# Second feed-forward layer: gate/up blocks 4+5 and 7+8 computed as pairs with a seven-product (Strassen-Winograd) scheme, with the weight stream, row sums and buffer budget adapted

A Trainium2 kernel in Tile, reviewed for correctness before it was run.

## The reference

~~~python
import jax, jax.numpy as jnp
from jax import lax
import numpy as np
D_MODEL = 1024
BATCH = 1
SEQ = 256
DEPTH = 1
MIX_WIDTH = D_MODEL
HEAD_DIM = 64
ATTN_WIDTH = MIX_WIDTH // 2
GMLP_WIDTH = MIX_WIDTH - ATTN_WIDTH
N_ATTN_HEADS = ATTN_WIDTH // HEAD_DIM
N_GMLP_HEADS = GMLP_WIDTH // HEAD_DIM
GMLP_HEAD_DIM = GMLP_WIDTH // N_GMLP_HEADS
IN_PROJ_WIDTH = 3 * ATTN_WIDTH + 2 * GMLP_WIDTH
MOBA_BLOCK = 256
MOBA_TOPK = 3
Q_CHUNK = 32
GMLP_CHUNK = 128
D_FF = 2816
ROPE_THETA = 10000.0
NORM_EPS = 1e-6
N_MOD = 9
NEG_INF = -1e30
kernel_name = "hymba_moba_gmlp_macaron_adaln"
def rmsnorm(x, g):
    xf = x.astype(jnp.float32)
    y = xf * lax.rsqrt(jnp.mean(xf * xf, axis=-1, keepdims=True) + NORM_EPS)
    return (y * g.astype(jnp.float32)).astype(x.dtype)
def layernorm(x, g, b):
    xf = x.astype(jnp.float32)
    mu = jnp.mean(xf, axis=-1, keepdims=True)
    var = jnp.mean(jnp.square(xf - mu), axis=-1, keepdims=True)
    y = (xf - mu) * lax.rsqrt(var + NORM_EPS)
    return (y * g.astype(jnp.float32) + b.astype(jnp.float32)).astype(x.dtype)
def modulate(x, shift, scale):
    return x * (1 + scale[:, None, :]) + shift[:, None, :]
def swiglu(x, w_gu, w_down):
    g, u = jnp.split(x @ w_gu, 2, axis=-1)
    return (jax.nn.silu(g) * u) @ w_down
def rope(x, pos):
    half = x.shape[-1] // 2
    inv_freq = ROPE_THETA ** (-jnp.arange(half, dtype=jnp.float32) / half)
    ang = pos[:, None] * inv_freq[None, :]
    cos = jnp.cos(ang)[None, :, None, :]
    sin = jnp.sin(ang)[None, :, None, :]
    xf = x.astype(jnp.float32)
    x1, x2 = xf[..., :half], xf[..., half:]
    return jnp.concatenate([x1 * cos - x2 * sin, x2 * cos + x1 * sin], axis=-1).astype(x.dtype)
def moba_attention(q, k, v):
    B, S, H, dh = q.shape
    n_blk = -(-S // MOBA_BLOCK)
    s_pad = n_blk * MOBA_BLOCK
    k_sel = min(MOBA_TOPK, n_blk)
    pad = ((0, 0), (0, s_pad - S), (0, 0), (0, 0))
    q, k, v = (jnp.pad(t, pad).transpose(0, 2, 1, 3) for t in (q, k, v))
    kb = k.reshape(B, H, n_blk, MOBA_BLOCK, dh)
    vb = v.reshape(B, H, n_blk, MOBA_BLOCK, dh)
    k_mean = jnp.mean(kb.astype(jnp.float32), axis=3)
    n_chunks = s_pad // Q_CHUNK
    q_chunks = q.reshape(B, H, n_chunks, Q_CHUNK, dh).transpose(2, 0, 1, 3, 4)
    scale = dh ** -0.5
    b_idx = jnp.arange(B)[:, None, None, None]
    h_idx = jnp.arange(H)[None, :, None, None]
    blk_ids = jnp.arange(n_blk)
    def one_chunk(args):
        qc, ci = args
        q_pos = ci * Q_CHUNK + jnp.arange(Q_CHUNK)
        own = q_pos[0] // MOBA_BLOCK
        gate = jnp.einsum('bhqd,bhnd->bhqn', qc.astype(jnp.float32), k_mean)
        gate = jnp.where(blk_ids < own, gate, NEG_INF)
        _, top_idx = lax.top_k(gate, k_sel)
        sel_valid = jnp.arange(k_sel) < own
        own_idx = jnp.broadcast_to(own, top_idx.shape[:-1] + (1,)).astype(top_idx.dtype)
        idx = jnp.concatenate([top_idx, own_idx], axis=-1)
        kg = kb[b_idx, h_idx, idx]
        vg = vb[b_idx, h_idx, idx]
        s = jnp.einsum('bhqd,bhqnkd->bhqnk', qc, kg).astype(jnp.float32) * scale
        key_pos = own * MOBA_BLOCK + jnp.arange(MOBA_BLOCK)
        own_mask = key_pos[None, :] <= q_pos[:, None]
        sel_mask = jnp.broadcast_to(sel_valid[None, :, None], (Q_CHUNK, k_sel, MOBA_BLOCK))
        mask = jnp.concatenate([sel_mask, own_mask[:, None, :]], axis=1)
        s = jnp.where(mask, s, NEG_INF)
        p = jax.nn.softmax(s.reshape(B, H, Q_CHUNK, -1), axis=-1).reshape(s.shape)
        return jnp.einsum('bhqnk,bhqnkd->bhqd', p.astype(vg.dtype), vg)
    out = lax.map(one_chunk, (q_chunks, jnp.arange(n_chunks)))
    out = out.transpose(1, 0, 3, 2, 4).reshape(B, s_pad, H, dh)[:, :S]
    return out.reshape(B, S, H * dh)
def gmlp_spatial_gating(u, v, ln_g, ln_b, w_s, b_s):
    B, S, _ = u.shape
    v = layernorm(v, ln_g, ln_b)
    n_c = S // GMLP_CHUNK
    causal = jnp.tril(jnp.ones((GMLP_CHUNK, GMLP_CHUNK), dtype=bool))
    w = jnp.where(causal[None], w_s, 0)
    vc = v.reshape(B, n_c, GMLP_CHUNK, N_GMLP_HEADS, GMLP_HEAD_DIM)
    mixed = jnp.einsum('hts,bnshd->bnthd', w, vc) + b_s.T[None, None, :, :, None]
    return u * mixed.reshape(B, S, GMLP_WIDTH)
def setup_inputs(seed: int = 0) -> dict:
    key = jax.random.key(seed)
    ks = jax.random.split(key, 20)
    f32 = jnp.float32
    nrm = lambda k, shape, s: jax.random.normal(k, shape, f32) * s
    L, D = DEPTH, D_MODEL
    return {
        "x": nrm(ks[0], (BATCH, SEQ, D), 1.0),
        "c": nrm(ks[1], (BATCH, D), 1.0),
        "w_ada": nrm(ks[2], (L, D, N_MOD * D), 0.5 * D ** -0.5),
        "b_ada": nrm(ks[3], (L, N_MOD * D), 0.01),
        "norm_ffn1": 1.0 + nrm(ks[4], (L, D), 0.01),
        "w_ffn1_gu": nrm(ks[5], (L, D, 2 * D_FF), D ** -0.5),
        "w_ffn1_down": nrm(ks[6], (L, D_FF, D), D_FF ** -0.5),
        "norm_mix": 1.0 + nrm(ks[7], (L, D), 0.01),
        "w_in": nrm(ks[8], (L, D, IN_PROJ_WIDTH), D ** -0.5),
        "gmlp_ln_g": 1.0 + nrm(ks[9], (L, GMLP_WIDTH), 0.01),
        "gmlp_ln_b": nrm(ks[10], (L, GMLP_WIDTH), 0.01),
        "gmlp_w_s": nrm(ks[11], (L, N_GMLP_HEADS, GMLP_CHUNK, GMLP_CHUNK), GMLP_CHUNK ** -0.5),
        "gmlp_b_s": 1.0 + nrm(ks[12], (L, N_GMLP_HEADS, GMLP_CHUNK), 0.01),
        "g_attn_out": 1.0 + nrm(ks[13], (L, ATTN_WIDTH), 0.01),
        "g_gmlp_out": 1.0 + nrm(ks[14], (L, GMLP_WIDTH), 0.01),
        "w_out": nrm(ks[15], (L, MIX_WIDTH, D), MIX_WIDTH ** -0.5),
        "norm_ffn2": 1.0 + nrm(ks[16], (L, D), 0.01),
        "w_ffn2_gu": nrm(ks[17], (L, D, 2 * D_FF), D ** -0.5),
        "w_ffn2_down": nrm(ks[18], (L, D_FF, D), D_FF ** -0.5),
        "norm_final": 1.0 + nrm(ks[19], (D,), 0.01),
    }
def reference(x, c, w_ada, b_ada, norm_ffn1, w_ffn1_gu, w_ffn1_down, norm_mix, w_in,
              gmlp_ln_g, gmlp_ln_b, gmlp_w_s, gmlp_b_s, g_attn_out, g_gmlp_out, w_out,
              norm_ffn2, w_ffn2_gu, w_ffn2_down, norm_final):
    B, S, D = x.shape
    pos = jnp.arange(S, dtype=jnp.float32)
    c_act = jax.nn.silu(c)
    h = x
    for l in range(DEPTH):
        mod = c_act @ w_ada[l] + b_ada[l]
        (sh1, sc1, gt1, sh2, sc2, gt2, sh3, sc3, gt3) = jnp.split(mod, N_MOD, axis=-1)
        y = modulate(rmsnorm(h, norm_ffn1[l]), sh1, sc1)
        h = h + 0.5 * gt1[:, None, :] * swiglu(y, w_ffn1_gu[l], w_ffn1_down[l])
        y = modulate(rmsnorm(h, norm_mix[l]), sh2, sc2)
        proj = y @ w_in[l]
        q, k, v, gu, gv = jnp.split(
            proj, np.cumsum([ATTN_WIDTH, ATTN_WIDTH, ATTN_WIDTH, GMLP_WIDTH]).tolist(), axis=-1)
        q = rope(q.reshape(B, S, N_ATTN_HEADS, HEAD_DIM), pos)
        k = rope(k.reshape(B, S, N_ATTN_HEADS, HEAD_DIM), pos)
        v = v.reshape(B, S, N_ATTN_HEADS, HEAD_DIM)
        attn_out = moba_attention(q, k, v)
        gmlp_out = gmlp_spatial_gating(jax.nn.gelu(gu), jax.nn.gelu(gv), gmlp_ln_g[l],
                                       gmlp_ln_b[l], gmlp_w_s[l], gmlp_b_s[l])
        merged = jnp.concatenate([rmsnorm(attn_out, g_attn_out[l]),
                                  rmsnorm(gmlp_out, g_gmlp_out[l])], axis=-1)
        h = h + gt2[:, None, :] * (merged @ w_out[l])
        y = modulate(rmsnorm(h, norm_ffn2[l]), sh3, sc3)
        h = h + 0.5 * gt3[:, None, :] * swiglu(y, w_ffn2_gu[l], w_ffn2_down[l])
    return rmsnorm(h, norm_final)
_first_inputs = setup_inputs
def setup_inputs(seed=0):
    import zlib
    import numpy as np
    out = dict(_first_inputs(seed))
    spreads = {}
    factors = {'b_ada': 4.248,
     'norm_ffn1': 8.0,
     'norm_mix': 8.0,
     'gmlp_ln_g': 8.0,
     'gmlp_ln_b': 8.0,
     'gmlp_b_s': 8.0,
     'g_attn_out': 8.0,
     'g_gmlp_out': 8.0,
     'norm_ffn2': 8.0,
     'norm_final': 5.68}
    for name, (base, spread) in spreads.items():
        noise = np.random.default_rng([zlib.crc32(name.encode()), seed]).standard_normal(out[name].shape)
        drawn = base * np.exp(spread * noise) if base else spread * noise
        out[name] = __import__('jax').numpy.asarray(drawn.astype(out[name].dtype))
    for name, factor in factors.items():
        out[name] = (out[name] * factor).astype(out[name].dtype)
    return out
_narrow_inputs = setup_inputs
def setup_inputs(seed=0):
    out = dict(_narrow_inputs(seed))
    wider = {'gmlp_ln_g': 12.0,
     'gmlp_ln_b': 12.0,
     'gmlp_b_s': 12.0,
     'g_attn_out': 12.0,
     'g_gmlp_out': 12.0,
     'norm_ffn2': 6.98,
     'norm_final': 6.66}
    for name, times in wider.items():
        mean = out[name].mean()
        out[name] = (mean + times * (out[name] - mean)).astype(out[name].dtype)
    return out
_drawn_inputs = setup_inputs
def setup_inputs(seed=0):
    import zlib
    import numpy as np
    out = dict(_drawn_inputs(seed))
    spreads = {}
    factors = {'gmlp_ln_g': 3.041, 'gmlp_ln_b': 2.921}
    for name, (base, spread) in spreads.items():
        noise = np.random.default_rng([zlib.crc32(name.encode()), seed]).standard_normal(out[name].shape)
        drawn = base * np.exp(spread * noise) if base else spread * noise
        out[name] = __import__('jax').numpy.asarray(drawn.astype(out[name].dtype))
    for name, factor in factors.items():
        out[name] = (out[name] * factor).astype(out[name].dtype)
    return out
~~~

## The kernel before

This version passed the check below.

Parts that the change does not touch are left out, as marked.

~~~python
from contextlib import ExitStack
import concourse.bass as bass
import concourse.tile as tile
from concourse import mybir
from concourse.masks import make_identity
from concourse._compat import with_exitstack
F32 = mybir.dt.float32
F32R = mybir.dt.float32r
AF = mybir.ActivationFunctionType
ALU = mybir.AluOpType
AX = mybir.AxisListType
P = 128
D = 1024
S = 256
NT = S // P
KT = D // P
FF = 2816
NB = FF // 256
NH = 8
DH = 64
EPS = 1e-6
NEG = -1e30
NFIRST = 4
FW = NFIRST * 256
UNITS = 22
WBUFS = 10
RBUFS = 8
HOLD = 3
AHEAD = 4
LEAD = 1
GAP = 3
DOWNS = {4: (0, 1), 5: (2, 3), 6: (4,), 7: (5,), 8: (6,), 9: (7,)}
FORDER = (2, 3, 0, 1)
OPEN = """
e.1.0 e.0.0 d.0.0 d.0.1 s.0.v e.1.1 e.0.1 d.1.0 s.1.v e.1.2 x.0.0.1.a b x.0.1.3.a a.1.0 x.1.0.1.a a.0.0 e.0.2 p p p p
p p p p p p p p p p p p p p p p p p t.0 x.1.1.3.a c.1.0 c.0.0 t.1 g.0.0.0.1.a d.1.1 t.2 G.0.0.0.1 y.0 t.3 p p p p p
q.1.v l.0 m.0.0.0 g.0.0.1.1.a q.0.a G.0.0.1.1 q.3.a q.2.v g.0.1.0.1.a m.0.0.1 d.2.0 g.0.1.1.1.a G.0.1.0.1 G.0.1.1.1
m.0.1.0 a.1.1 e.1.3 g.1.0.0.1.a m.0.1.1 g.1.0.1.1.a a.0.1 e.0.3 c.1.1 c.0.1 d.2.1 G.1.0.0.1 y.1 l.1 G.1.0.1.1 m.1.0.0
g.1.1.0.1.a a.1.2 d.3.0 g.1.1.1.1.a m.1.0.1 G.1.1.0.1 g.2.0.0.2.a e.1.4 G.1.1.1.1 a.0.2 m.1.1.0 e.0.4 c.1.2 c.0.2
m.1.1.1 d.3.1 G.2.0.0.2 y.2 l.2 d.4.0 a.1.3 g.2.1.0.2.a m.2.0.0 G.2.1.0.2 e.1.5 g.3.0.0.2.a m.2.0.1 a.0.3 e.0.5
m.2.1.0 c.1.3 c.0.3 d.4.1 G.3.0.0.2 y.3 m.2.1.1 l.3 d.5.0 a.1.4 g.3.1.0.2.a m.3.0.0 G.3.1.0.2 e.1.6 m.3.0.1
g.4.0.0.2.a a.0.4 e.0.6 m.3.1.0 c.1.4 c.0.4 d.5.1 G.4.0.0.2 y.4 m.3.1.1 l.4 d.6.0 a.1.5 m.4.0.0 g.4.1.0.2.a G.4.1.0.2
e.1.7 m.4.0.1 g.5.0.0.2.a a.0.5 e.0.7 m.4.1.0 c.1.5 c.0.5 d.6.1 G.5.0.0.2 y.5 m.4.1.1 l.5 d.7.0 a.1.6 m.5.0.0
g.5.1.0.2.a G.5.1.0.2 d.7.1 m.5.0.1 g.6.0.0.2.a a.0.6 m.5.1.0 c.1.6 c.0.6 G.6.0.0.2 y.6 m.5.1.1 l.6 a.1.7 m.6.0.0
g.6.1.0.2.a G.6.1.0.2 m.6.0.1 g.7.0.0.2.a a.0.7 m.6.1.0 g.7.1.0.2.a c.1.7 c.0.7 G.7.0.0.2 y.7 m.6.1.1 l.7 z k u
G.7.1.0.2 m.7.0.0 w.0 w.1 m.7.0.1 A.0.0 A.0.1 w.2 m.7.1.0 A.1.0 m.7.1.1 A.1.1 w.3
"""
MIX = """
# ... lines 49 to 53 left out
P.1.v.1 w sc.1.1 P.1.gv.2 sc.1.0 sc.1.3 mx.1.1 w w mx.1.3 sc.1.2 w mx.1.0 f mx.1.2 P.0.gv.3 P.0.gv.1 ex.0.1 vt.1
ex.1.0 pt.0.3 f pt.0.1 f ex.1.1 f w f P.1.gv.1 f ex.1.3 w ex.1.2 w P.0.gv.0 P.0.gv.2 gv.0 P.0.gu.1 P.1.gv.3
pv.0.3 gs.0 pt.0.2 P.1.gv.0 pv.0.1 gv.1 pt.0.0 gn.0 w gs.1 pv.0.2 pt.1.0 P.1.gu.0 P.0.gu.0 P.1.gu.2 pv.0.0 as.0
pt.1.1 pt.1.2 gn.1 P.1.gu.1 aq.0 P.0.gu.2 w f P.0.gu.3 pv.1.1 pt.1.3 gu.0 an.0 pv.1.0 f mt.0.0 P.1.gu.3 f pv.1.2
pv.1.3 f gu.1 f ga.0 ml.0.0 as.1 w aq.1 ga.1 gb.0 wo.0.1.0 gq.0 an.1 wo.0.1.1 gb.1 gq.1 wo.0.0.1 mt.0.1 gw.0 w f
mt.1.0 ml.1.0 gw.1 f w wo.0.0.0 w wo.0.3.0 f mt.1.1 wo.0.2.0 w wo.0.2.1 wo.0.3.1 ml.0.1 ml.1.1 f R.f.0.0 R.f.0.1
f S.f.0 f f Z.f.0.0 f wo.1.1.0 wo.1.3.0 wo.1.0.0 wo.1.2.0 Z.f.0.1 wo.1.3.1 Y.f.0.0 wo.1.2.1 Y.f.0.1 wo.1.0.1
# ... lines 61 to 77 left out
def _vector_cost(name, out, args):
    return 0.06 + _columns(args[0] if name == "tensor_reduce" else out) / 960
def _tensor_cost(name, out, args):
    if name == "transpose":
        return 0.107
    return _columns(out) / 2400 * (1 if args[1].dtype == F32R else 4)
@with_exitstack
def tile_decoder_layer(ctx: ExitStack, tc, i, out):
    nc = tc.nc
    vec, ten = Paced(nc.vector, _vector_cost), Paced(nc.tensor, _tensor_cost)
    wp = ctx.enter_context(tc.tile_pool(name="wp", bufs=WBUFS))
    const = ctx.enter_context(tc.tile_pool(name="const", bufs=1))
    sm = ctx.enter_context(tc.tile_pool(name="sm", bufs=4))
    opening = ExitStack()
    op = opening.enter_context(tc.tile_pool(name="opening", bufs=4))
    ps_acc = ctx.enter_context(tc.tile_pool(name="ps_acc", bufs=4, space=bass.MemoryType.PSUM))
    ps_mm = ctx.enter_context(tc.tile_pool(name="ps_mm", bufs=2, space=bass.MemoryType.PSUM))
    ps_tr = ctx.enter_context(tc.tile_pool(name="ps_tr", bufs=2, space=bass.MemoryType.PSUM))
    def row_bcast(ap, n):
        return bass.AP(tensor=ap.tensor, offset=ap.offset, ap=[[0, P], [1, n]])
    def unit(name, shape, dtype=F32):
        return units[0].tile(shape, dtype, tag="u", name=name)
    units = []
    def open_units():
        opening.close()
        units.append(ctx.enter_context(tc.tile_pool(name="u2", bufs=UNITS)))
    def psa(name):
        return ps_acc.tile([P, 512], F32, tag="acc", name=name)
    def psm(name):
        return ps_mm.tile([P, 512], F32, tag="mm", name=name)
    def pst(name):
        return ps_tr.tile([P, 512], F32, tag="tr", name=name)
    def tsl(t):
        return slice(t * P, (t + 1) * P)
    def nsl(n):
        return slice(n * 512, (n + 1) * 512)
    c_one = const.tile([1, D], F32, name="c_one")
    cols = const.tile([P, 88], F32, name="cols")
    h = [const.tile([P, D], F32, name=f"h{t}") for t in range(NT)]
    nc.scalar.dma_start(cols, i["cols"])
    nc.sync.dma_start(c_one, i["c"])
    for t in range(NT):
        nc.sync.dma_start(h[t], i["x"][0, tsl(t), :])
    c_col, b_sh, b_sc, n_w = cols[:, 0:8], {}, {}, {}
    for x, comp in enumerate((0, 3, 6)):
        b_sh[comp] = cols[:, 8 + x * 24:16 + x * 24]
        b_sc[comp + 1] = cols[:, 16 + x * 24:24 + x * 24]
        n_w[comp + 1] = cols[:, 24 + x * 24:32 + x * 24]
    bs_col = cols[:, 80:88]
    ones = const.tile([1, P], F32, name="ones")
    vec.memset(ones, 1.0)
    mhalf = const.tile([P, 1], F32, name="mhalf")
    vec.memset(mhalf, -0.5)
    warm = const.tile([1, P], F32, name="warm")
    nc.scalar.activation(warm, ones, AF.Silu)
    c_row = const.tile([P, D], F32, name="c_row")
    for n in range(2):
        p = pst(f"pc{n}")
        ten.matmul(p, ones, c_one[:, nsl(n)], start=True, stop=True)
        nc.scalar.activation(c_row[:, nsl(n)], p, AF.Silu)
    ident = const.tile([P, P], F32, name="ident")
    make_identity(nc, ident)
    onesr = const.tile([P, P], F32R, name="onesr")
    vec.tensor_scalar(onesr, ident, 0.0, 1.0, op0=ALU.mult, op1=ALU.add)
    identr = const.tile([P, P], F32R, name="identr")
    vec.tensor_copy(identr, ident)
    maskr = const.tile([P, 2, P], F32R, name="maskr")
    def make_mask():
        mask = op.tile([P, P], F32, name="mask", bufs=1)
        nc.gpsimd.memset(mask, 0.0)
        nc.gpsimd.affine_select(out=mask, in_=mask, pattern=[[-1, P]], base=0,
                                channel_multiplier=1, compare_op=ALU.is_ge, fill=NEG)
        vec.tensor_scalar(maskr[:, 0, :], mask, 0.0, None, op0=ALU.mult)
        vec.tensor_copy(maskr[:, 1, :], mask)
    weights, fill = [], []
    ready, unused, live = {}, set(), set()
    keep, fill_at, auto = [0], [0.0], [False]
    def add_weight(key, srcs, shape, n=1024):
        def run():
            nm = "_".join(str(x) for x in key)
            raw = wp.tile([P, 1024], F32, tag="raw", name=f"raw_{nm}", bufs=RBUFS)
            wh = wp.tile([P, 1024], F32R, tag="wh", name=f"wh_{nm}")
            wl = wp.tile([P, 1024], F32R, tag="wl", name=f"wl_{nm}")
            for view, src in srcs(raw[:, :n]):
                nc.sync.dma_start(view, src)
            nc.scalar.activation(wh[:, :n], raw[:, :n], AF.Copy)
            vec.tensor_tensor(wl[:, :n], raw[:, :n], wh[:, :n].bitcast(F32), op=ALU.subtract)
            ready[key] = (shape(wh[:, :n]), shape(wl[:, :n]))
            unused.add(key)
            live.add(key)
        weights.append((key, run))
    def gu_item(tag, w, b, kq):
        def srcs(raw):
            yield raw, w[b, kq]
        add_weight((tag, b, kq), srcs, lambda t: t.rearrange("p (k n) -> p k n", k=2))
    def cols_item(tag, w, c, kq):
        def srcs(raw):
            yield raw, w[c, kq]
        add_weight((tag, kq), srcs, lambda t: t.rearrange("p (k n) -> p k n", k=2))
    def rows_item(tag, w, b, k):
        def srcs(raw):
            r0 = b * 256 + k * P
            yield raw, w[r0:r0 + P, :]
        add_weight((tag, b, k), srcs, lambda t: t)
    adaacc, adahl, adarow = {}, {}, {}
    spare = [pst]
    GATES = (2, 5, 8)
    def ada_item(comp, k):
        def run():
            raw = wp.tile([P, 1024], F32, tag="raw", bufs=RBUFS, name=f"ada{comp}_{k}")
            if comp in GATES:
                if k == 0:
                    adaacc[comp] = const.tile([P, D], F32, tag="acc", name=f"acc{comp}", bufs=1)
                    nc.gpsimd.memset(adaacc[comp], 0.0)
                    nc.gpsimd.dma_start(adaacc[comp][0:1, :], i["b_ada"][0:1, comp * D:(comp + 1) * D])
                acc = adaacc[comp]
                nc.sync.dma_start(raw, i["w_gate"][GATES.index(comp), tsl(k), :])
                vec.scalar_tensor_tensor(acc, raw, c_col[:, k:k + 1], acc, op0=ALU.mult, op1=ALU.add)
            else:
                nc.sync.dma_start(raw, i["w_shsc"][COMPS.index(comp), tsl(k), :])
                ada_sum(comp, k, raw)
        fill.append((("ada", comp, k), run))
    def ada_sum(comp, k, raw):
        if comp not in adaacc:
            adaacc[comp] = sm.tile([P, KT], F32, tag="adasum", name=f"sum{comp}")
        vec.scalar_tensor_tensor(raw, raw, 1.0, c_row, op0=ALU.mult, op1=ALU.mult,
                                 accum_out=adaacc[comp][:, k:k + 1])
    COMPS = (0, 1, 3, 4, 6, 7)
    def ada_split(comp):
        def run():
            adahl[comp] = []
            for n in range(2):
                ah = unit(f"acch{comp}_{n}", [P, 512], F32R)
                al = unit(f"accl{comp}_{n}", [P, 512], F32R)
                nc.scalar.activation(ah, adaacc[comp][:, nsl(n)], AF.Copy)
                vec.tensor_tensor(al, adaacc[comp][:, nsl(n)], ah.bitcast(F32), op=ALU.subtract)
                adahl[comp].append((ah, al))
        fill.append((("adas", comp), run))
    def ada_row(comp, mul):
        def run():
            r = const.tile([P, D], F32, tag="adarow", name=f"ada_row{comp}", bufs=2)
            for n in range(2):
                ah, al = adahl[comp][n]
                p = spare[0](f"pada{comp}_{n}")
                ten.matmul(p, onesr, ah, start=True, stop=False)
                ten.matmul(p, onesr, al, start=False, stop=True)
                nc.scalar.activation(r[:, nsl(n)], p, AF.Copy, scale=mul)
            adarow[comp] = r
        fill.append((("adar", comp), run))
    adacol = {}
    def ada_col(comp, ks=slice(0, KT)):
        if comp not in adacol:
            adacol[comp] = sm.tile([P, KT], F32, tag="adacol", name=f"ada_col{comp}")
        r = adacol[comp][:, ks]
        if comp in b_sh:
            vec.tensor_tensor(r, adaacc[comp][:, ks], b_sh[comp][:, ks], op=ALU.add)
        elif ks.stop - ks.start == 1:
            vec.scalar_tensor_tensor(r, adaacc[comp][:, ks], b_sc[comp][:, ks], n_w[comp][:, ks],
                                     op0=ALU.add, op1=ALU.mult)
        else:
            vec.tensor_tensor(r, adaacc[comp][:, ks], b_sc[comp][:, ks], op=ALU.add)
            vec.tensor_tensor(r, r, n_w[comp][:, ks], op=ALU.mult)
    nrow = {}
    def norm_row(name, ap):
        def run():
            nrow[name] = [unit(f"{name}{n}", [P, 512]) for n in range(2)]
            for n in range(2):
                nc.sync.dma_start(nrow[name][n], row_bcast(ap[nsl(n)], 512))
        fill.append((("row", name), run))
    def upto(items, key):
        while any(k == key for k, _ in items):
            items.pop(0)[1]()
    def done(key):
        live.discard(key)
    def need(key):
        if key not in ready:
            upto(weights, key)
        unused.discard(key)
        return ready[key]
    def tick():
        vec.t = max(vec.t, ten.t)
        while auto[0] and vec.t < ten.t + LEAD:
            if not fillers(1):
                return
    def fillers(n):
        for _ in range(n):
            w = weights and len(live) < WBUFS
            f = len(fill) > keep[0] and ten.t >= fill_at[0]
            if w and (len(unused) < AHEAD or not f):
                weights.pop(0)[1]()
            elif f:
                if fill[0][0][0] == "ada":
                    fill_at[0] = max(fill_at[0], ten.t) + GAP
                fill.pop(0)[1]()
            else:
                return False
        return True
    def rstd_of(parts, name):
        v = sm.tile([P, 1], F32, tag="var", name=f"v_{name}")
        r = sm.tile([P, 1], F32, tag="rstd", name=f"r_{name}")
        if len(parts) == 2:
            vec.tensor_scalar(v, parts[0], parts[1], EPS, op0=ALU.add, op1=ALU.add)
        else:
            (nc.gpsimd if units else vec).tensor_scalar(v, parts[0], EPS, None, op0=ALU.add)
        nc.gpsimd.tensor_tensor(r, v, mhalf, op=ALU.pow)
        return r
    def mean_sq(x, n, name, junk=None):
        ss = sm.tile([P, 1], F32, tag="ss", name=f"ss_{name}", bufs=6)
        if junk is None:
            junk = unit(f"j_{name}", [P, 512])
        nc.scalar.activation(junk, x, AF.Square, scale=float(n) ** -0.5, accum_out=ss)
        return ss
    yh = const.tile([P, KT, S], F32R, name="yh")
    yl = const.tile([P, KT, S], F32R, name="yl")
    def transposed(src, name):
        p = pst(f"tr_{name}")
        for k in range(4):
            ten.transpose(p[:, tsl(k)], src[:, tsl(k)], ident)
        return p
    def split_into(p, dh, dl):
        pv = p.rearrange("p (k n) -> p k n", k=4)
        nc.scalar.activation(dh, pv, AF.Copy)
        vec.tensor_tensor(dl, pv, dh.bitcast(F32), op=ALU.subtract)
    def mm3(ps, lh, ll, wh, wl, first, last):
        ten.matmul(ps, lh, wh, start=first, stop=False)
        ten.matmul(ps, ll, wh, start=False, stop=False)
        ten.matmul(ps, lh, wl, start=False, stop=last)
        tick()
    def mm3w(bank, c, wh, wl, mh, ml, first, last):
        o = bank[:, c, :]
        ten.matmul(o, wh, mh, start=first and c == 0, stop=False, skip_group_check=True)
        ten.matmul(o, wh, ml, start=False, stop=False, skip_group_check=True)
        ten.matmul(o, wl, mh, start=False, stop=last and c == 1, skip_group_check=True)
        tick()
    def mm3w_all(banks, wh, wl, mh, ml, first, last):
        for x, (w, m) in enumerate(((wh, mh), (wl, mh), (wh, ml))):
            for c in range(2):
                for q, bank in enumerate(banks):
                    cs = slice((q * 2 + c) * P, (q * 2 + c + 1) * P)
                    ten.matmul(bank[:, c, :], w[:, cs], m, start=first and x == 0 and c == 0,
                               stop=last and x == 2 and c == 1, skip_group_check=True)
            tick()
    def k_part(ps, t, kq, key, first=None, last=None):
        wh, wl = need(key + (kq,))
        for k in range(2):
            kk = kq * 2 + k
            mm3(ps, yh[:, kk, tsl(t)], yl[:, kk, tsl(t)], wh[:, k, :], wl[:, k, :],
                kk == 0 if first is None else first and k == 0, kk == KT - 1 if last is None else last and k == 1)
    def out_rows(po, t, lh, ll, w, first, last):
        wh, wl = w
        ops = []
        for n in range(2):
            for a, x, st, sp in ((lh, wh, first, False), (lh, wl, False, False), (ll, wh, False, last)):
                ops.append(lambda n=n, a=a, x=x, st=st, sp=sp: ten.matmul(
                    po[t][n], a, x[:, nsl(n)], start=st, stop=sp))
        return ops
    def run(ops, n=None):
        for _ in range(len(ops) if n is None else min(n, len(ops))):
            ops.pop(0)()
            tick()
    class Ffn:
        def __init__(self, name):
            self.name = name
            self.a, self.pa = {}, {}
            self.po = None
        def act_t(self, b, t, ps):
            sg = unit(f"sg_{self.name}{b}{t}", [P, 256])
            a = unit(f"a_{self.name}{b}{t}", [P, 256])
            nc.scalar.activation(sg, ps[:, 0:256], AF.Silu)
            vec.tensor_tensor(a, sg, ps[:, 256:512], op=ALU.mult)
            self.pa.setdefault(b, {})[t] = a
        def act(self, b, g, u):
            sg = unit(f"sg_{self.name}{b}", [P, 2, S])
            a = unit(f"a_{self.name}{b}", [P, 2, S])
            nc.scalar.activation(sg, g, AF.Silu)
            vec.tensor_tensor(a, sg, u, op=ALU.mult)
            self.pa[b] = a
        def turn(self, b):
            pv = self.pa[b]
            if isinstance(pv, dict):
                pv = pst(f"pa_{self.name}{b}").rearrange("p (k n) -> p k n", k=2)
                for t in range(NT):
                    for k in range(2):
                        ten.transpose(pv[:, k, tsl(t)], self.pa[b][t][:, tsl(k)], ident)
            ah = unit(f"ah_{self.name}{b}", [P, 2, S], F32R)
            al = unit(f"al_{self.name}{b}", [P, 2, S], F32R)
            nc.scalar.activation(ah, pv, AF.Copy)
            vec.tensor_tensor(al, pv, ah.bitcast(F32), op=ALU.subtract)
            self.a[b] = (ah, al)
        def gate_up(self, b, turns=()):
            get, spare[0] = (psm, pst) if b % 2 == 0 else (pst, psm)
            banks = [get(f"p{q}{self.name}{b}").rearrange("p (c n) -> p c n", c=2) for q in "gu"]
            turns = list(turns)
            for kq in range(4):
                wh, wl = need(("gu" + self.name, b, kq))
                for k in range(2):
                    kk = kq * 2 + k
                    for q in range(2):
                        for c in range(2):
                            cs = slice(q * 256 + c * P, q * 256 + c * P + P)
                            mm3w(banks[q], c, wh[:, k, cs], wl[:, k, cs], yh[:, kk, :], yl[:, kk, :], kk == 0, kk == KT - 1)
                    if turns and kq:
                        self.turn(turns.pop(0))
                done(("gu" + self.name, b, kq))
            self.act(b, *banks)
            spare[0] = pst
            assert not turns
        def down_ops(self, b, k, t, last=None):
            if self.po is None:
                self.po = [[psa(f"po{self.name}{t}{n}") for n in range(2)] for t in range(NT)]
            ah, al = self.a[b]
            return out_rows(self.po, t, ah[:, k, tsl(t)], al[:, k, tsl(t)], need(("d" + self.name, b, k)),
                            b == 0 and k == 0, (b == NB - 1 and k == 1) if last is None else last)
        def down(self, b, ts=range(NT), free=True):
            for k in range(2):
                for t in ts:
                    run(self.down_ops(b, k, t))
                if free:
                    done(("d" + self.name, b, k))
    class Chain:
        def __init__(self, t, name):
            self.t, self.name = t, name
            self.parts, self.z = [], {}
        def residual(self, n, po, gt):
            t = self.t
            s = nsl(n)
            tmp = unit(f"res_{self.name}{t}{n}", [P, 512])
            vec.tensor_tensor(tmp, po[t][n], gt[:, s], op=ALU.mult)
            vec.tensor_tensor(h[t][:, s], h[t][:, s], tmp, op=ALU.add)
            self.parts.append(mean_sq(h[t][:, s], D, f"{self.name}{t}{n}"))
        def rstd(self):
            self.r = rstd_of(self.parts, f"{self.name}{self.t}")
        def scaled(self, n):
            z = self.z[n] = unit(f"z_{self.name}{self.t}{n}", [P, 512])
            if n == 0:
                vec.tensor_scalar(z, h[self.t][:, nsl(n)], self.r, None, op0=ALU.mult)
            else:
                nc.scalar.activation(z, h[self.t][:, nsl(n)], AF.Copy, scale=self.r)
        def turn(self, n, scol, shcol):
            p = transposed(self.z[n], f"{self.name}{self.t}{n}")
            y = unit(f"y_{self.name}{self.t}{n}", [P, 4, P])
            for k in range(4):
                kk = n * 4 + k
                sc, sh = scol[:, kk:kk + 1], shcol[:, kk:kk + 1]
                nc.scalar.activation(y[:, k, :], p[:, tsl(k)], AF.Identity, scale=sc, bias=sh)
            ks = slice(n * 4, n * 4 + 4)
            dh, dl = yh[:, ks, tsl(self.t)], yl[:, ks, tsl(self.t)]
            nc.scalar.activation(dh, y, AF.Copy)
            vec.tensor_tensor(dl, y, dh.bitcast(F32), op=ALU.subtract)
    gu1, d1, w_in, w_out = i["gu1"], i["w_ffn1_down"][0], i["w_in"], i["w_out"][0]
    gu2, d2 = i["gu2"], i["w_ffn2_down"][0]
    def gu_plan(tag, b):
        return [(tag, b, kq) for kq in range(4)]
    def row_plan(tag, bs):
        return [(tag, b, k) for b in bs for k in range(2)]
    plan = []
    for b in range(NFIRST, NB):
        plan += gu_plan("gu1", b)
        plan += row_plan("d1", DOWNS.get(b, ()))
    plan += row_plan("d1", range(NB - HOLD, NB))
    def put_comp(comp, mul=None):
        for k in range(KT):
            ada_item(comp, k)
            if k == 5 and late:
                ada_row(*late.pop())
        if mul:
            ada_split(comp)
            late.append((comp, mul))
        else:
            fill.append((("adac", comp), lambda: ada_col(comp)))
    def put(e):
        if e[0] == "gu1":
            gu_item("gu1", gu1, e[1], e[2])
        elif e[0] == "gu2":
            gu_item("gu2", gu2, e[1], e[2])
        elif e[0] == "d1":
            rows_item("d1", d1, e[1], e[2])
        elif e[0] == "d2":
            rows_item("d2", d2, e[1], e[2])
        elif e[0] == "wo":
            rows_item("wo", w_out, e[1], e[2])
        elif e[0] == "in":
            cols_item("in" + e[1], w_in, e[2], e[3])
    for name, c in (("q", 0), ("k", 1), ("v", 2), ("gv", 4), ("gu", 3)):
        plan += [("in", name, c, kq) for kq in range(4)]
    plan += row_plan("wo", range(4))
    for b in range(NB):
        plan += gu_plan("gu2", b)
        if 2 <= b <= NB - HOLD + 1:
            plan += row_plan("d2", (b - 2,))
    plan += row_plan("d2", range(NB - HOLD, NB))
    for e in plan:
        put(e)
    late = []
    put_comp(2, 0.5)
    put_comp(3)
    put_comp(4)
    keep[0] = -len(fill)
    put_comp(5, 1.0)
    put_comp(6)
    put_comp(7)
    put_comp(8, 0.5)
    ada_row(*late.pop())
    norm_row("nfin", i["norm_final"])
    keep[0] += len(fill)
    f1 = Ffn("1")
    first, raws, xn, rx, xnT, ys, splits, px = {}, {}, {}, {}, {}, {}, {}, {}
    seen = set()
    def once(key, *before):
        assert key not in seen and all(x in seen for x in before), key
        seen.add(key)
    def count(*head):
        return sum(1 for k in seen if k[:len(head)] == head)
    def open_s(t, e):
        xn[t] = op.tile([P, D], F32, tag="x", name=f"xn{t}", bufs=2)
        ss = sm.tile([P, 1], F32, tag="ss", name=f"ss_x{t}", bufs=6)
        if e == "v":
            vec.scalar_tensor_tensor(xn[t], h[t], 1.0 / D, h[t], op0=ALU.mult, op1=ALU.mult, accum_out=ss)
        else:
            nc.scalar.activation(xn[t], h[t], AF.Square, scale=float(D) ** -0.5, accum_out=ss)
        rx[t] = rstd_of([ss], f"x{t}")
    def open_x(t, j, n, e):
        s = slice(j * 256, (j + n) * 256)
        if e == "v":
            vec.tensor_scalar(xn[t][:, s], h[t][:, s], rx[t], None, op0=ALU.mult)
        else:
            nc.scalar.activation(xn[t][:, s], h[t][:, s], AF.Copy, scale=rx[t])
        for q in range(j, j + n):
            xn[t, q] = True
    def open_b():
        sc = cols[:, 8:80].rearrange("p (x y k) -> p x y k", x=3, y=3)[:, :, 1, :]
        vec.tensor_scalar(sc, sc, 1.0, None, op0=ALU.add)
    def open_z():
        nc.scalar.activation(c_col, c_col, AF.Silu)
    def open_t(j):
        assert (0, j) in xn and (1, j) in xn
        px[j] = psa(f"px{j}").rearrange("p (k n) -> p k n", k=2)
        for j2 in range(2):
            for t in range(NT):
                ten.transpose(px[j][:, j2, tsl(t)], xn[t][:, tsl(2 * j + j2)], ident)
    def open_q(j, e):
        xnT[j] = op.tile([P, 2, S], F32, tag="xT", name=f"xnT{j}")
        ks = slice(1 if j == 0 else 0, 2)
        if e == "v":
            vec.tensor_copy(xnT[j][:, ks, :], px[j][:, ks, :])
        else:
            nc.scalar.activation(xnT[j][:, ks, :], px[j][:, ks, :], AF.Copy)
    def raw_of(key):
        assert len(raws) < RBUFS
        raws[key] = wp.tile([P, 1024], F32, tag="raw", bufs=RBUFS, name="raw_" + "_".join(str(x) for x in key))
# ... lines 528 to 536 left out
    def open_y(j):
        js = slice(j, j + 1)
        once(("y", j), ("c", 0, j), ("c", 1, j))
        y = ys[j] = op.tile([P, S], F32, tag="y0", name=f"y0_{j}", bufs=3)
# ... lines 541 to 552 left out
    def open_g(j, x, c, n, e):
        for q in range(c, c + n):
            once(("g", j, x, q))
        if (j, x) not in splits:
            splits[j, x] = [wp.tile([P, 2, 512], F32R, tag=f"w{q}", name=f"w{q}_first_{j}_{x}") for q in "hl"]
# ... lines 558 to 600 left out
    auto[0] = True
    waiting = list(FORDER)
    for b in range(NFIRST, NB):
        f1.gate_up(b, [waiting.pop(0) for _ in range(min(4, len(waiting)))])
        waiting.append(b)
        for x in DOWNS.get(b, ()):
            if x not in f1.a:
                f1.turn(x)
                waiting.remove(x)
            f1.down(x)
    seen.clear()
# ... lines 612 to 647 left out
    rope = const.tile([P, NT, 2, 32], F32, name="rope")
# ... lines 649 to 673 left out
    def step_gs(t):
        once(("gs", t), ("gv", t))
        st = sm.tile([P, 6], F32, tag="bst", name=f"bst{t}")
        mv = v_mv[t] = sm.tile([P, 2], F32, tag="bmv", name=f"bmv{t}")
# ... lines 678 to 714 left out
    merged = {}
    def step_mt(half, t):
        once(("mt", half, t), ("an", t) if half == 0 else ("gw", t))
        p = transposed((attn, gated)[half][t], f"mg{half}{t}")
        dh = unit(f"mh{half}{t}", [P, 4, P], F32R)
        nc.scalar.activation(dh, p.rearrange("p (k n) -> p k n", k=4), AF.Copy)
        merged[half, t] = (dh, p)
    def step_ml(half, t):
        once(("ml", half, t), ("mt", half, t))
        dh, p = merged[half, t]
# ... lines 725 to 767 left out
    def step_mx(t, q):
        once(("mx", t, q), ("sc", t, q))
        hb, par, h0 = sc_of(t, q)
        if t not in sums:
            sums[t] = (sm.tile([P, NH], F32, tag="mx", name=f"mx{t}"), sm.tile([P, NH], F32, tag="su", name=f"su{t}"))
# ... lines 773 to 807 left out
    def step_as(t):
        once(("as", t))
        assert count("pv", t) == NH // 2
        rz = sm.tile([P, NH], F32, tag="rz", name=f"rz{t}")
        vec.reciprocal(rz, sums[t][1])
        o = unit(f"o{t}", [P, NH, DH])
        vec.tensor_tensor(o, p_v[t].rearrange("p (h d) -> p h d", h=NH),
                          rz[:, :, None].to_broadcast([P, NH, DH]), op=ALU.mult)
        attn[t] = o.rearrange("p h d -> p (h d)")
    def step_aq(t):
        once(("aq", t), ("as", t))
        attn_r[t] = rstd_of([mean_sq(attn[t], 512, f"o{t}")], f"o{t}")
    def step_an(t):
        once(("an", t), ("aq", t))
        vec.scalar_tensor_tensor(attn[t], attn[t], attn_r[t], a_out, op0=ALU.mult, op1=ALU.mult)
    def step_wo(t, b, k):
        once(("wo", t, b, k), ("ml", b // 2, t))
        if t not in po:
            po[t] = [(psm, psa)[t](f"pw{t}{n}") for n in range(2)]
        dh, dl = merged[b // 2, t]
        kk = b % 2 * 2 + k
        n = count("wo", t)
        run(out_rows(po, t, dh[:, kk, :], dl[:, kk, :], need(("wo", b, k)), n == 1, n == 8))
        if count("wo", 0, b, k) + count("wo", 1, b, k) == 2:
            done(("wo", b, k))
    ps2 = {}
    def step_g(t, b, kq):
        if (t, b) not in ps2:
            ps2[t, b] = psm(f"pg2{b}{t}")
        n = count("g", t, b)
        once(("g", t, b, kq), ("Y", "f", t, kq // 2))
        k_part(ps2[t, b], t, kq, ("gu2", b), n == 0, n == 3)
        if count("g", 0, b, kq) + count("g", 1, b, kq) == 2:
            done(("gu2", b, kq))
    def step_x(t, b):
        once(("x", t, b))
        assert count("g", t, b) == 4
        f2.act_t(b, t, ps2[t, b])
    def step_w():
        weights.pop(0)[1]()
    def step_f():
        fill.pop(0)[1]()
    steps = {k[5:]: v for k, v in locals().items() if k.startswith("step_")}
    steps["wo"] = step_wo
    owed = [0]
    auto[0] = False
    for e in MIX.split():
        if e == "w":
            owed[0] += 1
        else:
            e = e.split(".")
            steps[e[0]](*[int(x) if x.isdigit() else x for x in e[1:]])
        while owed[0] and weights and len(live) < WBUFS:
            owed[0] -= 1
            step_w()
    auto[0] = True
    keep[0] = 0
    waiting = [0, 1]
    for b in range(2, NB):
        f2.gate_up(b, waiting)
        waiting = [b]
        if b <= NB - HOLD + 1:
            f2.down(b - 2)
    last = waiting.pop()
    for b in waiting:
        f2.turn(b)
    for t in range(NT):
        c = Chain(t, "z")
        z = [unit(f"zo{t}{n}", [P, 512]) for n in range(2)]
        def add(n, po, o, square=True):
            s = slice(n * 512 + o.start, n * 512 + o.stop)
            tmp = unit(f"res_z{t}{s.start}", [P, o.stop - o.start])
            vec.tensor_tensor(tmp, po, adarow[8][:, s], op=ALU.mult)
            vec.tensor_tensor(h[t][:, s], h[t][:, s], tmp, op=ALU.add)
            if square:
                c.parts.append(mean_sq(h[t][:, s], D, f"z{t}{s.start}", tmp))
                vec.tensor_tensor(z[n][:, o], h[t][:, s], nrow["nfin"][n][:, o], op=ALU.mult)
        for n in range(2):
            apart = (t, n) == (NT - 1, 1)
            for b in range(NB - HOLD, NB - 1 if apart else NB):
                if b == NB - 2 and last not in f2.a:
                    f2.turn(last)
                for k in range(2):
                    end = b == NB - 2 and k == 1 if apart else None
                    run(f2.down_ops(b, k, t, end)[3 * n:3 * n + 3])
            add(n, f2.po[t][n], slice(0, 512), not apart)
        if apart:
            for q in range(2):
                o = slice(q * 256, q * 256 + 256)
                pe = psm(f"pe{q}")[:, 0:256]
                for k in range(2):
                    ah, al = f2.a[last]
                    wh, wl = need(("d2", last, k))
                    mm3(pe, ah[:, k, tsl(t)], al[:, k, tsl(t)], wh[:, 512 + o.start:512 + o.stop],
                        wl[:, 512 + o.start:512 + o.stop], k == 0, k == 1)
                add(1, pe, o)
            v = sm.tile([P, 1], F32, tag="var", name=f"v2_z{t}")
            vec.tensor_tensor(v, c.parts[0], c.parts[1], op=ALU.add)
            c.parts = [v, c.parts[2]]
        c.rstd()
        vec.tensor_scalar(z[0], z[0], c.r, None, op0=ALU.mult)
        nc.scalar.activation(z[1], z[1], AF.Copy, scale=c.r)
        for n in range(2):
            (nc.sync, nc.scalar)[n].dma_start(out[0, tsl(t), nsl(n)], z[n])
def _lay_out(a):
    import numpy as np
    def gate_up(w):
        return w.reshape(4, 2, P, 2, NB, 256).transpose(4, 0, 2, 1, 3, 5).reshape(NB, 4, P, 1024)
    def col(v):
        return v.reshape(-1, P).T
# ... lines 918 to 920 left out
    for comp, norm in ((0, "norm_ffn1"), (3, "norm_mix"), (6, "norm_ffn2")):
        cols += [col(b[comp]), col(b[comp + 1]), col(a[norm][0])]
    cols.append(a["gmlp_b_s"][0].T)
    inv = (np.float32(10000.0) ** (-np.arange(32, dtype=np.float32) / np.float32(32))).astype(np.float32)
    ang = np.arange(S, dtype=np.float32)[:, None] * inv[None, :]
# ... lines 926 to 939 left out
def kernel(**inputs):
# ... lines 941 to 946 left out
    for name, a in _lay_out(inputs).items():
        arrays[f"in_{name}_dram"] = a
        args[name] = nc.dram_tensor(f"in_{name}_dram", a.shape, _mybir.dt.from_np(a.dtype), kind="ExternalInput").ap()
    out = nc.dram_tensor("out_0_dram", (1, S, D), F32, kind="ExternalOutput").ap()
# ... lines 951 to 956 left out
~~~

## The change

Two pairs of gate/up column blocks in the second feed-forward layer are computed with seven half-size products instead of eight, treating token tiles × K-halves × blocks as a 2×2 block multiplication. Weight differences are formed in place in the raw buffers as the stream is split into high and low parts. The activation sums S1 to S4 are built once, during blocks 2 and 3, from the retained fp32 tiles. Two more unit slots are paid for by moving `c_one` into the opening pool, and row broadcasts are held back while a pair occupies the PSUM banks.

~~~diff
--- before.py
+++ after.py
@@ -21,13 +21,14 @@
 EPS = 1e-6
 NEG = -1e30
 NFIRST = 4
 FW = NFIRST * 256
-UNITS = 22
+UNITS = 24
 WBUFS = 10
 RBUFS = 8
 HOLD = 3
 AHEAD = 4
+PAIRS = (4, 7)
 LEAD = 1
 GAP = 3
 DOWNS = {4: (0, 1), 5: (2, 3), 6: (4,), 7: (5,), 8: (6,), 9: (7,)}
 FORDER = (2, 3, 0, 1)
@@ -110,9 +111,9 @@
     def tsl(t):
         return slice(t * P, (t + 1) * P)
     def nsl(n):
         return slice(n * 512, (n + 1) * 512)
-    c_one = const.tile([1, D], F32, name="c_one")
+    c_one = op.tile([1, D], F32, name="c_one", bufs=1)
     cols = const.tile([P, 88], F32, name="cols")
     h = [const.tile([P, D], F32, name=f"h{t}") for t in range(NT)]
     nc.scalar.dma_start(cols, i["cols"])
     nc.sync.dma_start(c_one, i["c"])
@@ -178,10 +179,57 @@
         def srcs(raw):
             r0 = b * 256 + k * P
             yield raw, w[r0:r0 + P, :]
         add_weight((tag, b, k), srcs, lambda t: t)
+    def add_pair(tag, w, b, extra):
+        part = {}
+        def load(name, blk, half):
+            for q in range(2):
+                part[name, q] = wp.tile([P, 1024], F32, tag="raw", name=f"raw_{tag}_{b}{name}{q}", bufs=RBUFS)
+                nc.sync.dma_start(part[name, q], w[blk, half * 2 + q])
+        def split(name, q, key):
+            raw = part[name, q]
+            wh = wp.tile([P, 1024], F32R, tag="wh", name=f"wh_{tag}_{b}{key}{q}")
+            wl = wp.tile([P, 1024], F32R, tag="wl", name=f"wl_{tag}_{b}{key}{q}")
+            nc.scalar.activation(wh, raw, AF.Copy)
+            vec.tensor_tensor(wl, raw, wh.bitcast(F32), op=ALU.subtract)
+            k = (tag, b, key, q)
+            ready[k] = tuple(t.rearrange("p (k n) -> p k n", k=2) for t in (wh, wl))
+            unused.add(k)
+            live.add(k)
+        def minus(to, x, y, q):
+            vec.tensor_tensor(part[to, q], part[x, q], part[y, q], op=ALU.subtract)
+        def first(q):
+            if q == 0:
+                load("11", b, 0)
+            split("11", q, "P1")
+        def fifth(q):
+            if q == 0:
+                load("12", b + 1, 0)
+            minus("11", "12", "11", q)
+            split("11", q, "P5")
+        def sixth(q):
+            if q == 0:
+                load("22", b + 1, 1)
+            minus("12", "22", "12", q)
+            minus("11", "22", "11", q)
+            split("11", q, "P6")
+        def second(q):
+            if q == 0:
+                load("21", b, 1)
+            split("21", q, "P2")
+            minus("21", "21", "11", q)
+        steps = {"P1": first, "P5": fifth, "P6": sixth, "P2": second, "P7": lambda q: split("12", q, "P7"),
+                 "P3": lambda q: split("22", q, "P3"), "P4": lambda q: split("21", q, "P4")}
+        for x in ("P1", "P5", "P6", "P2", "P7", 0, "P3", "P4", 1):
+            if x in steps:
+                for q in range(2):
+                    weights.append(((tag, b, x, q), lambda f=steps[x], q=q: f(q)))
+            elif extra[x] is not None:
+                for e in row_plan("d2", (extra[x],)):
+                    put(e)
     adaacc, adahl, adarow = {}, {}, {}
-    spare = [pst]
+    spare, no_rows, sums_y, y_part = [pst], [False], {}, {}
     GATES = (2, 5, 8)
     def ada_item(comp, k):
         def run():
             raw = wp.tile([P, 1024], F32, tag="raw", bufs=RBUFS, name=f"ada{comp}_{k}")
@@ -261,9 +309,9 @@
                 return
     def fillers(n):
         for _ in range(n):
             w = weights and len(live) < WBUFS
-            f = len(fill) > keep[0] and ten.t >= fill_at[0]
+            f = len(fill) > keep[0] and ten.t >= fill_at[0] and not (no_rows[0] and fill[0][0][0] == "adar")
             if w and (len(unused) < AHEAD or not f):
                 weights.pop(0)[1]()
             elif f:
                 if fill[0][0][0] == "ada":
@@ -381,8 +429,64 @@
                 done(("gu" + self.name, b, kq))
             self.act(b, *banks)
             spare[0] = pst
             assert not turns
+        def pair(self, b, turns, downs):
+            tag, n = "gu" + self.name, f"{self.name}{b}"
+            turns = list(turns)
+            half = [slice(0, 4), slice(4, 8)]
+            def y(t, k):
+                return yh[:, half[k], tsl(t)], yl[:, half[k], tsl(t)]
+            def prod(bank, ops, key, fresh):
+                for q in range(2):
+                    wh, wl = need((tag, b, key, q))
+                    for k in range(2):
+                        st, sp, kk = fresh and q + k == 0, q + k == 2, q * 2 + k
+                        for x, (m, w) in enumerate(((0, wh), (1, wh), (0, wl))):
+                            ten.matmul(bank, ops[m][:, kk, :], w[:, k, :], start=st and x == 0, stop=sp and x == 2,
+                                       skip_group_check=not fresh)
+                        tick()
+                    done((tag, b, key, q))
+            def copy(bank, name):
+                u = unit(f"{name}_{n}", [P, 512])
+                nc.scalar.activation(u, bank, AF.Copy)
+                return u
+            def gated(blk, t, u, x):
+                nc.scalar.activation(u[:, 0:256], x[:, 0:256], AF.Silu)
+                vec.tensor_tensor(u[:, 0:256], u[:, 0:256], x[:, 256:512], op=ALU.mult)
+                self.pa.setdefault(blk, {})[t] = u[:, 0:256]
+            def summed(blk, t, u, bank):
+                vec.tensor_tensor(u, u, bank, op=ALU.add)
+                gated(blk, t, u, u)
+            no_rows[0] = True
+            pa, pc = psm(f"pA{n}"), psm(f"pC{n}")
+            prod(pa, y(0, 0), "P1", True)
+            u1 = copy(pa, "u1")
+            if turns:
+                self.turn(turns.pop(0))
+            prod(pc, sums_y[1], "P5", True)
+            if turns:
+                self.turn(turns.pop(0))
+            prod(pa, sums_y[2], "P6", False)
+            u2 = copy(pa, "u2")
+            pb = pst(f"pB{n}")
+            prod(pb, y(0, 1), "P2", True)
+            summed(b, 0, u1, pb)
+            prod(pa, sums_y[3], "P7", False)
+            u3 = copy(pa, "u3")
+            summed(b + 1, 1, u3, pc)
+            no_rows[0] = False
+            if downs[0] is not None:
+                self.down(downs[0])
+            no_rows[0] = True
+            prod(pc, sums_y[4], "P3", False)
+            summed(b + 1, 0, u2, pc)
+            prod(pa, y(1, 1), "P4", False)
+            gated(b, 1, unit(f"u4_{n}", [P, 512]), pa)
+            no_rows[0] = False
+            if downs[1] is not None:
+                self.down(downs[1])
+            assert not turns
         def down_ops(self, b, k, t, last=None):
             if self.po is None:
                 self.po = [[psa(f"po{self.name}{t}{n}") for n in range(2)] for t in range(NT)]
             ah, al = self.a[b]
@@ -419,8 +523,10 @@
             for k in range(4):
                 kk = n * 4 + k
                 sc, sh = scol[:, kk:kk + 1], shcol[:, kk:kk + 1]
                 nc.scalar.activation(y[:, k, :], p[:, tsl(k)], AF.Identity, scale=sc, bias=sh)
+            if self.name == "f":
+                y_part[self.t, n] = y
             ks = slice(n * 4, n * 4 + 4)
             dh, dl = yh[:, ks, tsl(self.t)], yl[:, ks, tsl(self.t)]
             nc.scalar.activation(dh, y, AF.Copy)
             vec.tensor_tensor(dl, y, dh.bitcast(F32), op=ALU.subtract)
@@ -449,8 +555,10 @@
         if e[0] == "gu1":
             gu_item("gu1", gu1, e[1], e[2])
         elif e[0] == "gu2":
             gu_item("gu2", gu2, e[1], e[2])
+        elif e[0] == "pair":
+            add_pair("gu2", gu2, e[1], pair_downs(e[1]))
         elif e[0] == "d1":
             rows_item("d1", d1, e[1], e[2])
         elif e[0] == "d2":
             rows_item("d2", d2, e[1], e[2])
@@ -460,12 +568,17 @@
             cols_item("in" + e[1], w_in, e[2], e[3])
     for name, c in (("q", 0), ("k", 1), ("v", 2), ("gv", 4), ("gu", 3)):
         plan += [("in", name, c, kq) for kq in range(4)]
     plan += row_plan("wo", range(4))
+    def pair_downs(b):
+        return tuple(x if x < NB - HOLD else None for x in (b - 2, b - 1))
     for b in range(NB):
-        plan += gu_plan("gu2", b)
-        if 2 <= b <= NB - HOLD + 1:
-            plan += row_plan("d2", (b - 2,))
+        if b in PAIRS:
+            plan.append(("pair", b))
+        elif b - 1 not in PAIRS:
+            plan += gu_plan("gu2", b)
+            if 2 <= b <= NB - HOLD + 1:
+                plan += row_plan("d2", (b - 2,))
     plan += row_plan("d2", range(NB - HOLD, NB))
     for e in plan:
         put(e)
     late = []
@@ -861,14 +974,30 @@
             owed[0] -= 1
             step_w()
     auto[0] = True
     keep[0] = 0
+    def sum_y(m):
+        to, x, y, o = {1: ((1, 1), (1, 0), (1, 1), ALU.add), 3: ((1, 0), (0, 0), (1, 0), ALU.subtract),
+                       2: ((0, 0), (1, 1), (0, 0), ALU.subtract), 4: ((0, 1), (0, 1), (0, 0), ALU.subtract)}[m]
+        z = y_part[to]
+        vec.tensor_tensor(z, y_part[x], y_part[y], op=o)
+        zh, zl = (unit(f"s{m}{q}", [P, 4, P], F32R) for q in "hl")
+        nc.scalar.activation(zh, z, AF.Copy)
+        vec.tensor_tensor(zl, z, zh.bitcast(F32), op=ALU.subtract)
+        sums_y[m] = (zh, zl)
     waiting = [0, 1]
+    due = {2: (1, 3), 3: (2, 4)}
     for b in range(2, NB):
-        f2.gate_up(b, waiting)
-        waiting = [b]
-        if b <= NB - HOLD + 1:
-            f2.down(b - 2)
+        if b in PAIRS:
+            f2.pair(b, waiting, pair_downs(b))
+            waiting = [b, b + 1]
+        elif b - 1 not in PAIRS:
+            f2.gate_up(b, waiting)
+            waiting = [b]
+            for m in due.get(b, ()):
+                sum_y(m)
+            if b <= NB - HOLD + 1:
+                f2.down(b - 2)
     last = waiting.pop()
     for b in waiting:
         f2.turn(b)
     for t in range(NT):
~~~

## The check

The check is the build for the chip, then a run in the instruction-level simulator with its race detector on. The run must end, and the outputs must be finite and agree with the reference within bounds. The ways it can end:

A. it passes
B. a data race: two accesses to the same memory (SBUF, PSUM or DRAM) that nothing orders, a PSUM bank conflict among them
C. a semaphore race: a wait that different increments can meet, or an increment or clear that is not ordered with a wait and can change what the wait sees
D. deadlock or hang: instructions wait on each other for ever, whether the build finds the cycle, the simulator stops, or the run times out
E. NaN or inf turns up in an output or on the way
F. wrong values: finite, but they differ from the reference by more than the check allows
G. a read of memory that was never written or still holds another tile's data, or an access out of bounds
H. the build refuses the kernel: no space, an operand or instruction that the hardware rules do not allow, or a check of the builder such as low-precision accumulation
I. the chip stops the program with an error

## The review, before the run

**Algebra (safe).**
- `sum_y` runs in the order 1, 3, 2, 4. It gives S1=A21+A22, S3=A11−A21 (before A11 is overwritten), S2=S1−A11 and S4=A12−S2.
- On the weight side, `fifth` makes T1=B12−B11. `sixth` makes T3=B22−B12 and T2=B22−T1. `second` leaves B21−T2, which is −T4.
- The outputs are P1+P2, U2+P5+P3, U3−P4 and U3+P5. They land at (b,0), (b+1,0), (b,1) and (b+1,1), which is correct.
- Half 0 is kq 0–1, matching `w[blk, half * 2 + q]`.

**PSUM accumulation (safe).** `pa` and `pc` open with one full-width `start`. Later products use `start=False`, so the written bits stay set. Tile orders each `copy` against the next matmul on the same tile. Each VectorE op reads at most one PSUM tensor.

**Raw slots (tight, fits).** After `load("21", b, 1)`, the live tiles are 11, 12, 22 and 21, two each: 8 = `RBUFS`. No raw tile is allocated before `minus("21", "21", "11", q)` frees one. Ada and row tiles in between are transient.

**Weight order (safe).** The list order P1, P5, P6, P2, P7, d2(b−2), P3, P4, d2(b−1) equals the order of use in `pair`. `done` follows each use, so `wh`/`wl` stay within 10.

**Unit slots (safe).** The peak in a pair is about 15: eight sum tiles, two `ah`/`al` pairs and up to three `u` tiles. Up to six more serve `nfin` and the component-8 split. That is about 21 of 24.

**SBUF (safe).** `c_one` gives back 4 KiB from `const`, exactly two 2 KiB units. It is last read by the opening matmuls.

**Fill queue (safe).** `no_rows` only delays `adar`. At most about eleven items remain after MIX, and blocks 2, 3, 6, 9 and 10 leave time to drain them.

**Numerics (likely safe).** The three-term high/low products are kept, and Winograd growth is a small factor.

**Transpose banks (least trusted).** `pair` stores its results as a dict: `self.pa.setdefault(blk, {})[t] = u[:, 0:256]`. For a dict, `turn` needs a PSUM tile: `pv = pst(f"pa_{self.name}{b}")`. The `tr` tag has two slots.

Trace of `waiting`:
- b=2 turns 0 and 1, which are dicts from `act_t`. b is even, so its banks are in `psm`. Fine.
- b=3 turns 2, and pair 4 turns 3. Both are plain tiles and need no `tr` slot.
- b=6 turns 4 and 5, which are dicts. b is even, so its banks are in `psm`. Fine.
- Pair 7 turns 6, a plain tile.
- b=9 turns 7 and 8, which are dicts. b is odd.

For odd b, `get, spare[0] = (psm, pst) if b % 2 == 0 else (pst, psm)` puts both gate and up banks in `pst`. They are first written at kq=0 and stay live until `self.act(b, *banks)`. At kq=1, `turn(7)` asks for a third `tr` tile from two slots.

Reordering cannot rescue this:
- Even if the remaining block-9 matmuls could run ahead of the blocked transposes, the banks would stay held.
- The banks are freed only by `act(9)`, which first writes `sg_29` and `a_29` under tag `u`.
- Those come after `ah_27` and `al_27` in the same tag, and first writes within a tag keep code order.
- `ah_27` reads the transposes, which wait for a `tr` slot.

The cycle is: transposes of 7 → a block-9 bank → `act(9)` → `ah_27` → transposes of 7. The old code never met it, because in the second layer only blocks 0 and 1 were dicts and they were turned at even b=2. The second pair starts at odd 7, so its results are turned at odd 9. The `no_rows` guard covers only the row broadcasts.

Chances: A 8%, B 1%, C 1%, D 82%, E 1%, F 3%, G 1%, H 2%, I 1%.

Forecast: D

## The result

The version deadlocked.

~~~text
DeadlockException: Deadlock detected!
Tile pa_27_4766 (needed by I-4767, InstMatmult from kernel.py::72) is waiting for a slot of tag 'tr' of pool 'ps_tr' (bufs=2); all of that tag's slots are held by pg29_4710, pu29_4711.
If the tiles on a line above must be live at the same time, raise bufs= for their tag or give some of them another tag.
  line 1080, in kernel: with _tile.TileContext(nc) as tc:
~~~

## The repair

A later version passed the same check. Against the failing version:

~~~diff
--- before.py
+++ after.py
@@ -397,19 +397,19 @@
         def act(self, b, g, u):
             sg = unit(f"sg_{self.name}{b}", [P, 2, S])
             a = unit(f"a_{self.name}{b}", [P, 2, S])
             nc.scalar.activation(sg, g, AF.Silu)
             vec.tensor_tensor(a, sg, u, op=ALU.mult)
             self.pa[b] = a
         def turn(self, b):
             pv = self.pa[b]
             if isinstance(pv, dict):
-                pv = pst(f"pa_{self.name}{b}").rearrange("p (k n) -> p k n", k=2)
+                pv = spare[0](f"pa_{self.name}{b}").rearrange("p (k n) -> p k n", k=2)
                 for t in range(NT):
                     for k in range(2):
                         ten.transpose(pv[:, k, tsl(t)], self.pa[b][t][:, tsl(k)], ident)
             ah = unit(f"ah_{self.name}{b}", [P, 2, S], F32R)
             al = unit(f"al_{self.name}{b}", [P, 2, S], F32R)
             nc.scalar.activation(ah, pv, AF.Copy)
             vec.tensor_tensor(al, pv, ah.bitcast(F32), op=ALU.subtract)
             self.a[b] = (ah, al)
         def gate_up(self, b, turns=()):
~~~

## Why

**The lines.** `gate_up` picks its two banks by parity: `get, spare[0] = (psm, pst) if b % 2 == 0 else (pst, psm)`. For odd b both banks are tiles of tag `tr`, which has two slots. The old `turn` takes one more tile of that tag whenever the block is stored as a dict, so under an odd b it asks for a third: `pv = pst(f"pa_{self.name}{b}")`.

The change makes this meeting possible. In `pair`, `self.pa.setdefault(blk, {})[t] = u[:, 0:256]` stores both blocks as dicts, and the loop passes them on with `waiting = [b, b + 1]`. With `PAIRS = (4, 7)`, blocks 4 and 5 are turned in `gate_up(6)`, where the banks are in `ps_mm`. Blocks 7 and 8 are turned in `gate_up(9)`, where the banks are in `ps_tr`. Before the change, the second layer's only dicts were blocks 0 and 1, turned in `gate_up(2)`.

**The order in `gate_up(9)`.**
1. The holders come first. `pg29` and `pu29` are first written by the matmuls of kq=0 and take both `tr` slots.
2. The waiter comes next. `if turns and kq:` first fires at kq=1, k=0 and calls `turn(7)`, whose transposes are the first write of `pa_27`.
3. The release comes last. `self.act(b, *banks)` holds the final reads of both banks, after kq=3.

So `pa_27` waits for a slot of `pg29` or `pu29`, as the tool says. Those two slots come free only with the reads in `act(9)`.

The matmuls of kq 1 to 3 do not read the result of `turn(7)`, so moving them ahead might seem a way out. It does not help, because `act(9)` first writes `sg_29`, a tile of tag `u`. `ah_27` is an earlier tile of that tag in code order, and first writes within a tag keep that order. `ah_27` reads `pa_27`. The circle is: `pa_27` waits for a bank, the bank for `act(9)`, `act(9)` for `ah_27`, and `ah_27` for `pa_27`.

**The repair.** One line changes: `pv = spare[0](f"pa_{self.name}{b}")`. Whenever `gate_up` calls `turn`, `spare[0]` is the pool that the banks do not use. In `gate_up(9)` it is `psm`.

The last tenants of `ps_mm` before `gate_up(9)` are the banks of pair 7. Their final readers, `summed(b + 1, 0, u2, pc)` and `gated(b, 1, ...)`, stand earlier in the code. A slot therefore comes free without anything from `gate_up(9)`, and each `pa` tile is given back once its `ah` and `al` are written.

For even b, and outside `gate_up` in the code printed here, `spare[0]` is `pst`, so nothing changes there. This removes the cycle; it does not merely hide it.

The tool's hint to raise `bufs=` has no room. Four `acc`, two `mm` and two `tr` tiles of 2 KiB each already fill the eight PSUM banks.

**Not involved.** The repair leaves alone `UNITS`, the move of `c_one`, `add_pair`, `sum_y` and the order of products in `pair`. The later version passed with all of them. The `no_rows` guard stops the fill queue while an `adar` item is at its head, and it does not govern `turn`.

**Not settled.** Of the tiles involved, the message names only the waiting one and its two holders. The link through tag `u` follows from the allocation rule and the code, and the message does not show how far the remaining matmuls had been scheduled. Other cures, such as pairs whose dict blocks are all turned under an even b, were not run.

## On a chip

The fault stops the build, so no program from this version reaches a chip. If a program with the same slots and waits did, the code says it would hang, because the banks are released only after work that itself needs one of them. This rests on the code and the build's message; no chip run is shown.

## The review in hindsight

The review named the fault and the letter. The deciding step was following `waiting` through the trips up to b=9 and asking, for each, whether the block being turned is a dict and which pool holds the banks. That separated the first pair, "b=6 turns 4 and 5, which are dicts. b is even", from the second, "b=9 turns 7 and 8, which are dicts. b is odd." The tool then named the same tiles: `pa_27` waiting, `pg29` and `pu29` holding.

It also closed the way out that a scheduler might have had. It noted that, even if the matmuls could run ahead, `act(9)` still stands behind `ah_27` in tag `u`. The count of three tiles against two slots alone would show pressure but not a cycle.

One small weakness lies outside the fault. "At most about eleven items remain after MIX" was given without a count, and parts of `MIX` are left out above, so it could not be fully checked. The later version passed with the fill queue unchanged, and the claim played no part in the forecast.

## What to carry to other kernels

When a change gives a helper a new kind of input, find the branch that input takes and list the slots the branch asks for at every call site. Where buffers alternate by loop parity, check the odd and the even trip separately: here the first pair was harmless and the second deadlocked. A tile taken in the middle of a loop body should not come from a tag all of whose slots are held until that body ends; look for a pool that the trip leaves free, and check that a slot there comes free without work that stands behind the new tile. Before trusting reordering to break a cycle, check whether the releasing instruction stands behind the waiter in another tag's order.
